# A change to a kernel

A Trainium2 kernel in Tile. Each change is traced through the code before it is run; then its result is given, and at the end why.

## The inputs

From the reference program:

~~~python
D_MODEL = 1024
BATCH = 1
SEQ = 512
DEPTH = 1
GRID_W = 64
CTX_LEN = 256
GLA_HEADS = 4
GLA_DK = 64
GLA_DV = 128
GLA_KEY = GLA_HEADS * GLA_DK
GLA_VAL = GLA_HEADS * GLA_DV
GLA_RANK = 16
GLA_CHUNK = 64
GATE_NORMALIZER = 16.0
POOL_WINDOWS = (2, 4, 8, 16)
POOL_GROUPS = 4
POOL_CH = 128
POOL_WIDTH = POOL_GROUPS * POOL_CH
N_BRANCHES = 2
N_EXPERTS = 16
D_EXPERT = 1024
EC_CAPACITY = 2
EPS = 1e-6
CTX_COLS = (GLA_KEY, GLA_VAL, GLA_RANK, GLA_RANK)
N_CTX_COLS = GLA_KEY + GLA_VAL + 2 * GLA_RANK
ALL_COLS = (N_CTX_COLS, GLA_KEY, GLA_VAL, POOL_WIDTH, N_BRANCHES * D_MODEL)
D_IN = N_CTX_COLS + GLA_KEY + GLA_VAL + POOL_WIDTH + N_BRANCHES * D_MODEL
DEPTH_2 = 2
HEAD_DIM = 64
ROPE_THETA = 10000.0
NORM_EPS = 1e-6
QUERY_BLOCK = 128
N_MEM = 256
SWA_HEADS = 8
SWA_KV_HEADS = 2
SWA_WINDOW = 128
NSA_HEADS = 8
NSA_KV_GROUPS = 2
NSA_CMP_BLOCK = 32
NSA_CMP_STRIDE = 16
NSA_SEL_BLOCK = 64
NSA_N_SEL = 16
NSA_WINDOW = 512
NSA_FORCE_BONUS = 1e4
MLA_HEADS = 8
N_BRANCH = 3
def setup_inputs(seed=0):
    out = dict(first_inputs(seed))
    for name, value in second_inputs(seed + 1).items():
        if name != "x":
            out[name + "_2"] = value
    return out
def setup_inputs(seed=0):
    import zlib
    import numpy as np
    out = dict(_drawn_inputs(seed))
    spreads = {}
    factors = {'ctx': 2.72,
     'c_ctx': 3.761,
     'norm1_g': 6.382,
     'norm2_g': 7.023,
     'b_decay': 6.935,
     'gla_norm_g': 8.0,
     'swa_sinks_2': 5.187,
     'nsa_pe_k_2': 8.0,
     'nsa_pe_v_2': 2.712,
     'mla_q_norm_2': 4.65,
     'mla_kv_norm_2': 2.802,
     'norm_xattn_2': 3.425}
    for name, (base, spread) in spreads.items():
        noise = np.random.default_rng([zlib.crc32(name.encode()), seed]).standard_normal(out[name].shape)
        drawn = base * np.exp(spread * noise) if base else spread * noise
        out[name] = jnp.asarray(drawn.astype(out[name].dtype))
    for name, factor in factors.items():
        out[name] = (out[name] * factor).astype(out[name].dtype)
    return out
~~~

## The kernel

This version passes the check below. Parts that the changes do not touch are left out, as marked.

~~~python
import concourse.bass as bass
import concourse.tile as tile
from concourse import mybir
F32 = mybir.dt.float32
F32R = mybir.dt.float32r
I32 = mybir.dt.int32
U8 = mybir.dt.uint8
AF = mybir.ActivationFunctionType
ALU = mybir.AluOpType
AX = mybir.AxisListType.X
P = 128
T = 512
NT = 4
CT = 256
D = 1024
ND = 8
EPS = 1e-6
NEG = -1e30
class Kern:
    def __init__(self, tc, a, out, probe=None):
        self.tc, self.nc, self.a, self.out = tc, tc.nc, a, out
        self.probe = probe or (lambda *args: None)
    def bank(self, tag, bufs):
        return self.psum.tile([P, 512], F32, tag=tag, name=tag, bufs=bufs)
    def hi_lo(self, src, hi, lo, scale=None):
        nc = self.nc
        if scale is None:
            nc.scalar.copy(hi, src)
            nc.vector.tensor_tensor(lo, src, hi.bitcast(F32), op=ALU.subtract)
        else:
            nc.scalar.activation(hi, src, AF.Copy, scale=scale)
            nc.vector.scalar_tensor_tensor(lo, src, scale, hi.bitcast(F32), op0=ALU.mult, op1=ALU.subtract)
    def wraw(self, src, r0, nk, c0, C):
        raw = self.wp.tile([P, self.WR], F32, tag="wr", name="wr", bufs=self.WRB)
        raw = raw[:, :nk * C].rearrange("p (k c) -> p k c", c=C)
        self.nc.sync.dma_start(raw, src[r0:r0 + nk * P, c0:c0 + C].rearrange("(k p) c -> p k c", p=P))
        return raw
    def wtiles(self, nk, C):
        hi = self.wp.tile([P, self.WR], F32R, tag="wh", name="wh", bufs=self.WHB)
        lo = self.wp.tile([P, self.WR], F32R, tag="wl", name="wl", bufs=self.WHB)
        return tuple(t[:, :nk * C].rearrange("p (k c) -> p k c", c=C) for t in (hi, lo))
    def wload(self, src, r0, nk, c0, C):
        raw = self.wraw(src, r0, nk, c0, C)
        hi, lo = self.wtiles(nk, C)
        self.hi_lo(raw, hi, lo)
        return hi, lo
    def mm3(self, ps, w, x, ks, start=True, stop=True):
        nc = self.nc
        n = len(ks)
        for i, (kw, kx) in enumerate(ks):
            nc.tensor.matmul(ps, w[0](kw), x[0](kx), start=start and i == 0, stop=False)
            nc.tensor.matmul(ps, w[0](kw), x[1](kx), start=False, stop=False)
            nc.tensor.matmul(ps, w[1](kw), x[0](kx), start=False, stop=stop and i == n - 1)
    def proj_T(self, ps, w, c, M, x, n0, N, nk, start=True, stop=True, k0=0):
        self.mm3(
            ps,
            tuple((lambda k, t=t: t[:, k, c:c + M]) for t in w),
            tuple((lambda k, t=t: t[:, k, n0:n0 + N]) for t in x),
            [(k, k0 + k) for k in range(nk)], start, stop,
        )
    def proj_tok(self, ps, w, c, C, x, n0, nk, start=True, stop=True, k0=0):
        nc = self.nc
        for k in range(nk):
            xh, xl = (t[:, k0 + k, n0:n0 + P] for t in x)
            wh, wl = (t[:, k, c:c + C] for t in w)
            nc.tensor.matmul(ps, xh, wh, start=start and k == 0, stop=False)
            nc.tensor.matmul(ps, xh, wl, start=False, stop=False)
            nc.tensor.matmul(ps, xl, wh, start=False, stop=stop and k == nk - 1)
    def sq_acc(self, acc, src, first, N):
        nc = self.nc
        if first:
            nc.scalar.activation(acc, src, AF.Square)
            return
        sq = self.sp.tile([P, 512], F32, tag="tm", name="sq", bufs=5)
        nc.scalar.activation(sq[:, :N], src, AF.Square)
        nc.vector.tensor_tensor(acc, acc, sq[:, :N], op=ALU.add)
    def rstd(self, acc, n, N, dst):
        nc = self.nc
        nt = N // P
        ps = self.bank(self.pst, 2)
        for t in range(nt):
            nc.tensor.matmul(ps[:, t:t + 1], acc[:, t * P:(t + 1) * P], self.ones[:, 0:1], start=True, stop=True)
        v, y, w = (self.sp.tile([P, 4], F32, tag="rs", name="rs", bufs=6)[:, :nt] for _ in range(3))
        nc.vector.tensor_scalar(v, ps[:, :nt], 1.0 / n, EPS, op0=ALU.mult, op1=ALU.add)
# ... lines 85 to 90 left out
        ps = self.bank(self.pst, 2)
        for t in range(nt):
            nc.tensor.matmul(ps[:, t * P:(t + 1) * P], y[:, t:t + 1].to_broadcast([P, P]), self.ident, start=True, stop=True)
        nc.scalar.copy(dst, ps[:, :N])
    def load_T(self, src, ntok, dst):
        nc = self.nc
        nt = ntok // P
        for t in range(nt):
            tm = self.cp.tile([P, D], F32, tag="tm", name="tm", bufs=4)
# ... lines 100 to 103 left out
        for k in range(ND):
            ps = self.bank("t", 2)
            for t in range(nt):
                nc.tensor.transpose(ps[:, t * P:(t + 1) * P], tms[t][:, k * P:(k + 1) * P], self.ident)
            (nc.scalar.copy if k % 2 else nc.vector.tensor_copy)(dst[:, k], ps[:, :ntok])
    def columns(self, name, parts):
        nc = self.nc
        n = sum(v.shape[0] // P for v in parts)
        rows = self.tmp("rows")[:, :P]
        cols = self.cst.tile([P, n], F32, name=name)
        r, offs = 0, []
# ... lines 115 to 119 left out
        ps = self.bank(self.pst, 2)
        nc.tensor.transpose(ps[:, :n], rows[:n, :], self.ident[:n, :n])
        nc.vector.tensor_copy(cols, ps[:, :n])
        return cols, offs
    def run(self):
        tc, nc, a = self.tc, self.nc, self.a
        with tc.tile_pool(name="cst", bufs=1) as self.cst:
            cst = self.cst
            self.pst = "t"
            self.xT = cst.tile([P, ND, T], F32, name="xT")
            self.ident = self.const("k_ident")
            self.ones = cst.tile([P, P], F32, name="ones")
            nc.vector.memset(self.ones, 1.0)
            self.block1()
            self.block2()
    def const(self, name, dt=F32, pool=None):
        src = self.a[name]
        t = (pool or self.cst).tile(list(src.shape), dt, name=name)
        self.nc.gpsimd.dma_start(t, src)
        return t
    def block1(self):
        tc, nc, a = self.tc, self.nc, self.a
        self.WR, self.WRB, self.WHB = 1024, 3, 2
        with tc.tile_pool(name="wp1", bufs=1) as self.wp, tc.tile_pool(name="b1", bufs=1) as self.sp, tc.tile_pool(name="dr1", bufs=1, space=bass.MemoryType.DRAM) as self.dram:
            with tc.tile_pool(name="psA", bufs=1, space=bass.MemoryType.PSUM) as self.psum:
                names = ["norm1_g", "norm2_g", "ada_b", "final_norm_g", "pool_scale", "gla_norm_g", "c", "c_ctx"]
                flat = [a[n] if len(a[n].shape) == 1 else a[n][0] for n in names]
                cols, off = self.columns("cols1", flat)
                self.c1 = {n: cols[:, o:o + v.shape[0] // P] for n, o, v in zip(names, off, flat)}
                self.mixer1()
        self.WR, self.WRB, self.WHB = 1024, 6, 4
        with tc.tile_pool(name="wpm", bufs=1) as self.wp, tc.tile_pool(name="moe", bufs=1) as self.sp:
            self.moe()
    def ada_first(self):
        nc, a, sp = self.nc, self.a, self.sp
        cc = sp.tile([P, 2, ND], F32, name="cc")
        th = sp.tile([P, 2, ND], F32, name="cth")
        for i, n in enumerate(("c", "c_ctx")):
            nc.scalar.activation(th[:, i], self.c1[n], AF.Tanh, scale=0.5)
            nc.vector.scalar_tensor_tensor(cc[:, i], th[:, i], 1.0, self.c1[n], op0=ALU.add, op1=ALU.mult)
        nc.vector.tensor_scalar(cc, cc, 0.5, None, op0=ALU.mult)
        self.cc = cc
        row = self.cp.tile([2, 2048], F32, name="adarow")
        w = a["ada_w"][0]
        for n in range(4):
            ps = self.bank("mm", 3)
            for q in range(4):
                if q % 2:
                    raw = self.wraw(w, q * 256, 2, n * 512, 512)
                else:
                    raw = self.cp.tile([P, 2, 512], F32, tag="aw", name="aw", bufs=3)
                    nc.sync.dma_start(raw, w[q * 256:q * 256 + 256, n * 512:n * 512 + 512].rearrange("(k p) c -> p k c", p=P))
                for i in range(2):
                    k = 2 * q + i
                    nc.tensor.matmul(ps[:2, :], cc[:, :, k], raw[:, i, :], start=k == 0, stop=k == ND - 1)
            nc.vector.tensor_copy(row[:, n * 512:(n + 1) * 512], ps[:2, :])
        ps = self.bank("t", 2)
        for m in range(16):
            nc.tensor.transpose(ps[:, 2 * m:2 * m + 2], row[:, m * P:(m + 1) * P], self.ident[:2, :2])
        ada = self.cst.tile([P, 2, 16], F32, name="ada01")
        b = self.c1["ada_b"][:, 0:16]
        for i in range(2):
            nc.vector.tensor_tensor(ada[:, i], ps[:, 0:32].rearrange("p (m i) -> p i m", i=2)[:, i], b, op=ALU.add)
        for i in range(2):
            s = ada[:, i, 8:16]
            nc.vector.scalar_tensor_tensor(s, s, 1.0, self.c1["norm1_g"], op0=ALU.add, op1=ALU.mult)
        return ada
    def ada_part(self, n):
        nc = self.nc
        w = self.a["ada_w"][0]
        if n == 0:
            self.ada = self.cst.tile([P, 32], F32, name="ada25")
        acc = self.tmp("adaacc")
        for q in range(4):
            raw = self.wraw(w, q * 256, 2, 2048 + n * 512, 512)
            for i in range(2):
                k = 2 * q + i
                if k == 0:
                    nc.vector.tensor_scalar(acc, raw[:, i, :], self.cc[:, 0, k:k + 1], None, op0=ALU.mult)
                else:
                    nc.vector.scalar_tensor_tensor(acc, raw[:, i, :], self.cc[:, 0, k:k + 1], acc, op0=ALU.mult, op1=ALU.add)
        ps = self.bank("t", 2)
        for m in range(4):
            nc.tensor.matmul(ps[:, m:m + 1], acc[:, m * P:(m + 1) * P], self.ones[:, 0:1], start=True, stop=True)
        c = slice(4 * n, 4 * n + 4)
        nc.vector.tensor_tensor(self.ada[:, c], ps[:, 0:4], self.c1["ada_b"][:, 16 + 4 * n:20 + 4 * n], op=ALU.add)
        if n == 1:
            self.gt1 = self.ada[:, 0:8]
        if n == 7:
            ada = self.ada
            self.gt1, self.sh2, self.a2, self.gt2 = (ada[:, 8 * i:8 * i + 8] for i in range(4))
            nc.vector.scalar_tensor_tensor(self.a2, self.a2, 1.0, self.c1["norm2_g"], op0=ALU.add, op1=ALU.mult)
    def modulated(self, x, N, a, sh, hi, lo):
        nc, sp = self.nc, self.sp
        acc = sp.tile([P, 512], F32, tag="acc", name="acc", bufs=1)[:, :N]
        for k in range(ND):
            self.sq_acc(acc, x[:, k], k == 0, N)
        r = sp.tile([P, 512], F32, tag="rstd", name="rstd", bufs=1)[:, :N]
        self.rstd(acc, D, N, r)
        for k in range(ND):
            u = sp.tile([P, 512], F32, tag="tm", name="u", bufs=5)[:, :N]
            nc.vector.scalar_tensor_tensor(u, x[:, k], a[:, k:k + 1], r, op0=ALU.mult, op1=ALU.mult)
            nc.scalar.activation(hi[:, k], u, AF.Identity, bias=sh[:, k:k + 1])
            nc.vector.scalar_tensor_tensor(lo[:, k], u, sh[:, k:k + 1], hi[:, k].bitcast(F32), op0=ALU.add, op1=ALU.subtract)
    def mixer1(self):
        tc, nc, a, sp = self.tc, self.nc, self.a, self.sp
        hx = tuple(sp.tile([P, ND, T], F32R, name=f"hx{i}") for i in range(2))
        og = tuple(sp.tile([P, 4, T], F32R, name=f"og{i}") for i in range(2))
        W = a["w_in"][0]
        self.xd = self.dram.tile([ND, P, T], F32, name="xd")
        self.ud = self.dram.tile([4, P, T], F32, name="ud")
        self.gd = [self.dram.tile([ND, P, T], F32, name=f"gd{j}") for j in range(2)]
        vt = self.xT[:, 0:6]
        with tc.tile_pool(name="gla0", bufs=1) as gp:
            kd = [gp.tile([P, T + CT], F32, name=f"kd{h}") for h in range(4)]
            rT = gp.tile([33, T + CT], F32, name="rT")
            nc.vector.memset(rT[32:33, :], 1.0)
            with tc.tile_pool(name="b1c", bufs=1, side="right") as cp:
                self.cp = cp
                x = cp.tile([P, ND, T], F32, name="x")
                cT = cp.tile([P, ND, CT], F32, name="cT")
                hc = tuple(cp.tile([P, ND, CT], F32R, name=f"hc{i}") for i in range(2))
                self.load_T(a["x"][0], T, x)
                self.load_T(a["ctx"][0], CT, cT)
                ada = self.ada_first()
                self.modulated(x, T, ada[:, 0, 8:16], ada[:, 0, 0:8], *hx)
                self.modulated(cT, CT, ada[:, 1, 8:16], ada[:, 1, 0:8], *hc)
                for k in range(ND):
                    nc.gpsimd.dma_start(self.xd[k], x[:, k])
                self.probe("h1", hx[0][:, 0].bitcast(F32))
                both = ((hx, 0, T), (hc, T, CT))
                w = self.wload(W, 0, ND, 768, 32)
                for x, o, N in both:
                    ps = self.bank("mm", 3)
                    self.proj_T(ps[:32, :N], w, 0, 32, x, 0, N, ND)
                    nc.vector.tensor_copy(rT[0:32, o:o + N], ps[:32, :N])
                for b in range(2):
                    w = self.wload(W, 0, ND, b * P, P)
                    for x, o, N in both:
                        ps = self.bank("mm", 3)
                        self.proj_T(ps[:, :N], w, 0, P, x, 0, N, ND)
                        for s in range(2):
                            src = ps[s * 64:s * 64 + 64, :N]
                            nc.scalar.copy(kd[2 * b + s][0:64, o:o + N], src)
                            nc.vector.tensor_copy(kd[2 * b + s][64:128, o:o + N], src)
                for c in range(2):
                    w = [self.wload(W, q * 512, 4, 256 + c * 256, 256) for q in range(2)]
                    for t in range(6):
                        x, n0 = (hx, t * P) if t < 4 else (hc, (t - 4) * P)
                        ps = self.bank("mm", 3)
                        for q in range(2):
                            self.proj_tok(ps[:, :256], w[q], 0, 256, x, n0, 4, start=q == 0, stop=q == 1, k0=4 * q)
                        (nc.scalar.copy if t % 2 else nc.vector.tensor_copy)(vt[:, t, c * 256:c * 256 + 256], ps[:, :256])
            with tc.tile_pool(name="gla", bufs=1) as gp:
                self.gla(gp, hx, kd, vt, rT, og)
                for c in range(ND):
                    for j in range(2):
                        w = self.wload(W, 0, ND, 2080 + j * D + c * P, P)
                        ps = self.bank("mm", 3)
                        self.proj_T(ps, w, 0, P, hx, 0, T, ND)
                        g = self.gate_tile()
                        nc.scalar.activation(g, ps, AF.Tanh, scale=0.5)
                        nc.sync.dma_start(self.gd[j][c], g)
                    if c < 6:
                        self.ada_part(c)
                    if c % 2:
                        w = self.wload(W, 0, ND, 1568 + (c // 2) * P, P)
                        ps = self.bank("mm", 3)
                        self.proj_T(ps, w, 0, P, hx, 0, T, ND)
                        u = self.gate_tile()
                        nc.scalar.copy(u, ps)
                        nc.sync.dma_start(self.ud[c // 2], u)
                self.probe("free_gla", None)
        with tc.tile_pool(name="pm", bufs=1) as mo:
            pm = tuple(mo.tile([P, 4, T], F32R, name=f"pm{i}") for i in range(2))
            with tc.tile_pool(name="mo", bufs=1) as mo:
                with tc.tile_pool(name="plp", bufs=1, side="right") as pp:
                    self.pool_branch(pp, pm)
                self.mixer1_out(mo, hx, og, pm)
    def gate_tile(self):
        return self.sp.tile([P, T], F32, tag="gate", name="gate", bufs=3)
    def mixer1_out(self, sp, hx, og, pm):
        nc, a = self.nc, self.a
        r2 = self.cst.tile([P, T], F32, name="r2")
        y0 = sp.tile([P, ND, T], F32, name="ya")
        y = hx
        for j, (ww, src) in enumerate((("w_gla_proj", og), ("w_pool_proj", pm))):
            for c in range(ND):
                if j == 0 and c in (2, 5):
                    self.ada_part(6 + c // 5)
                g = self.gate_tile()
                nc.sync.dma_start(g, self.gd[j][c])
                w = self.wload(a[ww][0], 0, 4, c * P, P)
                ps = self.bank("mm", 3)
                self.proj_T(ps, w, 0, P, src, 0, T, 4)
                if j == 0:
                    nc.vector.scalar_tensor_tensor(y0[:, c], g, 1.0, ps, op0=ALU.add, op1=ALU.mult)
                    continue
                t = self.tmp("yt")
                nc.vector.scalar_tensor_tensor(t, g, 1.0, ps, op0=ALU.add, op1=ALU.mult)
                nc.gpsimd.tensor_tensor(t, t, y0[:, c], op=ALU.add)
                self.hi_lo(t, y[0][:, c], y[1][:, c], scale=0.5)
        acc = self.sp.tile([P, 512], F32, tag="acc", name="acc", bufs=1)
        for j in range(ND):
            w = self.wload(a["w_out"][0], 0, ND, j * P, P)
            ps = self.bank("mm", 3)
            self.proj_T(ps, w, 0, P, y, 0, T, ND)
            t = self.tmp("xo")
            nc.sync.dma_start(t, self.xd[j])
            nc.vector.scalar_tensor_tensor(self.xT[:, j], ps, self.gt1[:, j:j + 1], t, op0=ALU.mult, op1=ALU.add)
            self.sq_acc(acc, self.xT[:, j], j == 0, T)
        self.rstd(acc, D, T, r2)
        self.r2 = r2
        self.probe("x1T", self.xT)
    def gla(self, gp, hx, kd, vt, rT, og):
        nc, a, sp = self.nc, self.a, self.sp
        W = a["w_in"][0]
        NC, NX = T // 64, CT // 64
        upb = gp.tile([33, 512], F32, name="upb")
# ... lines 339 to 343 left out
        smask = gp.tile([P, 2, T], U8, name="smask")
# ... lines 345 to 347 left out
        la = gp.tile([P, 6, 512], F32, name="la")
        for t in range(6):
            ps = self.bank("mm", 3)
            nc.tensor.matmul(ps, rT[:, t * P:(t + 1) * P], upb, start=True, stop=True)
            e = gp.tile([P, 512], F32, tag="E", name="e", bufs=2)
# ... lines 353 to 357 left out
        big = lambda tag, bufs=1: gp.tile([P, T], F32, tag=tag, name=tag, bufs=bufs)
        psq = None
        for h in range(4):
            b, s = divmod(h, 2)
            if s == 0:
# ... lines 363 to 366 left out
                for s2 in range(2):
                    qd = gp.tile([P, T], F32, tag="qd", name="qd", bufs=2)
# ... lines 369 to 372 left out
            qd = qs[s]
            hc = slice(h * P, h * P + P)
            q1, q2, k3 = big("q1", 2), big("q2", 2), big("k3", 2)
            k4 = gp.tile([P, T + CT], F32, tag="k4", name="k4", bufs=2)
            dec = gp.tile([P, NC + NX], F32, tag="dec", name="dec", bufs=2)
            for o, n in ((0, NT), (T, 2)):
                N = n * P
# ... lines 380 to 386 left out
                B, E, M = big("B", 2)[:, :N], big("E", 2)[:, :N], big("M", 2)[:, :N]
# ... lines 388 to 391 left out
                for d, last in ((0, 63), (1, 0)):
                    r = slice(64 * d, 64 * d + 64)
                    nc.vector.tensor_copy(dec[r, c0:c0 + 2 * n], E3[r, :, last])
                if o == 0:
                    nc.vector.tensor_tensor(q1, qd, E, op=ALU.mult)
                    for d, mid in ((0, 31), (1, 32)):
                        r = slice(64 * d, 64 * d + 64)
                        nc.vector.tensor_tensor(M3[r], B3[r], B3[r, :, mid:mid + 1].to_broadcast([64, 2 * n, 64]), op=ALU.subtract)
                    E = big("E", 2)[:, :N]
                    nc.scalar.activation(E, M, AF.Exp)
                    nc.vector.tensor_tensor(q2, qd, E, op=ALU.mult)
                    E = big("E", 2)[:, :N]
                    nc.scalar.activation(E, M, AF.Exp, scale=-1.0)
                    nc.vector.tensor_tensor(k3, kd[h][:, 0:T], E, op=ALU.mult)
                    M = big("M", 2)[:, :N]
                    M3 = M.rearrange("p (n c) -> p n c", c=64)
                for d, last in ((0, 63), (1, 0)):
                    r = slice(64 * d, 64 * d + 64)
                    nc.vector.tensor_tensor(M3[r], B3[r, :, last:last + 1].to_broadcast([64, 2 * n, 64]), B3[r], op=ALU.subtract)
                E = big("E", 2)[:, :N]
                nc.scalar.activation(E, M, AF.Exp)
                nc.vector.tensor_tensor(k4[:, o:o + N], kd[h][:, o:o + N], E, op=ALU.mult)
            k4t = gp.tile([P, 6, P], F32, tag="k4t", name="k4t", bufs=1)
            for g, n in ((0, 4), (4, 2)):
                ps = self.bank("t", 2)
                for i in range(n):
                    nc.tensor.transpose(ps[:, i * P:(i + 1) * P], k4[:, (g + i) * P:(g + i + 1) * P], self.ident)
                (nc.scalar.copy if g else nc.vector.tensor_copy)(
                    k4t[:, g:g + n], ps[:, :n * P].rearrange("p (t c) -> p t c", c=P))
            kv = gp.tile([P, NC + NX, P], F32, tag="kv", name="kv", bufs=1)
            kv4 = kv.rearrange("p (t s) c -> p t s c", s=2)
            for t0, n in ((0, 4), (4, 2)):
                for s in range(2):
                    r = slice(64 * s, 64 * s + 64)
                    ps = self.bank("s", 2)
                    for i in range(n):
# ... lines 428 to 430 left out
            S = self.xT[:, 6:8].rearrange("p a (b c) -> p (a b) c", c=P)
            Sc = gp.tile([P, P], F32, tag="Sc", name="Sc", bufs=1)
            def step(dst, src, n, r):
                nc.vector.scalar_tensor_tensor(dst[r], src[r], dec[r, n:n + 1], kv[r, n], op0=ALU.mult, op1=ALU.add)
            seq = []
            for d in range(2):
                r = slice(64 * d, 64 * d + 64)
                cn, xn = list(range(NC, NC + NX)), list(range(NC))
                if d:
# ... lines 440 to 451 left out
            A = None
            for d in range(2):
                ps = self.bank("s", 2)
                r = slice(64 * d, 64 * d + 64)
                for t in range(NT):
                    tt = slice(t * P, (t + 1) * P)
                    nc.tensor.matmul(ps[:, tt], k3[r, tt], q2[r, tt], start=True, stop=True)
                sc = big("A", 2)
# ... lines 460 to 463 left out
                else:
                    A = sc
# ... lines 466 to 472 left out
            for t in range(NT):
                tt = slice(t * P, (t + 1) * P)
                nc.tensor.matmul(ps[:, tt], vt[:, t, hc], A[:, tt], start=True, stop=True)
                for n in (2 * t, 2 * t + 1):
# ... lines 477 to 481 left out
            acc = sp.tile([P, 512], F32, tag="tm", name="oacc", bufs=5)
            nc.scalar.activation(acc, o, AF.Square)
            r = sp.tile([P, 512], F32, tag="rstd", name="rstd", bufs=1)
            self.rstd(acc, P, T, r)
            nc.vector.scalar_tensor_tensor(o, o, self.c1["gla_norm_g"][:, 0:1], r, op0=ALU.mult, op1=ALU.mult)
            nc.vector.tensor_tensor(o, o, sg, op=ALU.mult)
            self.hi_lo(o, og[0][:, h], og[1][:, h], scale=0.5)
    def pool_branch(self, pp, pm):
        nc, a = self.nc, self.a
        rows, cols = self.const("k_prow", pool=pp), self.const("k_pcol", pool=pp)
        for g in range(4):
            box = pp.tile([P, NT, T], F32R, tag="box", name="box", bufs=2)
# ... lines 494 to 498 left out
            icnt = pp.tile([P, T], F32, tag="icnt", name="icnt", bufs=2)
            nc.gpsimd.dma_start(icnt, a["k_icnt"][g:g + 1, :].to_broadcast([P, T]))
            u = pp.tile([P, T], F32, tag="u0", name="u0", bufs=2)
            nc.sync.dma_start(u, self.ud[g])
            pt = self.bank("t", 2)
            for t in range(NT):
                nc.tensor.transpose(pt[:, t * P:(t + 1) * P], u[:, t * P:(t + 1) * P], self.ident)
            ut = [pp.tile([P, T], F32R, tag=f"ut{i}", name="ut", bufs=2) for i in range(2)]
            self.hi_lo(pt, *ut)
            ps = self.bank("s", 2)
            for t in range(NT):
                for i in range(2):
                    nc.tensor.matmul(ps, ut[i][:, t * P:(t + 1) * P], box[:, t], start=t + i == 0, stop=t == NT - 1 and i == 1)
            m = pp.tile([P, T], F32, tag="pmn", name="pmn", bufs=1)
            nc.vector.tensor_tensor(m, ps, icnt, op=ALU.mult)
            nc.vector.tensor_tensor(m, m, u, op=ALU.subtract)
            self.probe(f"pool{g}", m)
            mh = [pp.tile([P, T], F32R, tag=f"mh{i}", name="mh", bufs=2) for i in range(2)]
# ... lines 517 to 519 left out
            self.mm3(ps, tuple((lambda k, t=t: t[:, 0, :]) for t in wg), ((lambda k: mh[0]), (lambda k: mh[1])), [(0, 0)])
            self.hi_lo(ps, pm[0][:, g], pm[1][:, g], scale=self.c1["pool_scale"][:, g:g + 1])
    def moe(self):
        tc, nc, a, sp = self.tc, self.nc, self.a, self.sp
        E, CAP = 16, 64
        cst = self.cst
        xT = self.xT
        hh = [sp.tile([P, NT, D], F32R, name=f"hh{i}") for i in range(2)]
        oh = sp.tile([P, NT, E * CAP], F32R, name="oh")
        ohT = sp.tile([P, E // 2, T], F32R, name="ohT")
        wgt = sp.tile([CAP, E], F32, name="wgt")
        aff = sp.tile([P, NT, E], F32, name="aff")
        with tc.tile_pool(name="moe0", bufs=1) as mp, tc.tile_pool(name="psB", bufs=1, space=bass.MemoryType.PSUM) as self.psum:
            self.sp = sp = mp
            h2 = mp.tile([P, ND, T], F32, name="h2")
            wr = mp.tile([P, ND, E], F32, name="wrt")
# ... lines 536 to 538 left out
            wr2 = mp.tile([P, ND, E], F32, name="wr2")
# ... lines 540 to 546 left out
            lgc = mp.tile([E, 1], F32, name="lgc")
            nc.vector.tensor_copy(lgc, psc[:E, 0:1])
            lg = mp.tile([E, T], F32, name="lg")
            nc.vector.tensor_tensor(lg, psr[:E, :], self.r2[:E, :], op=ALU.mult)
            nc.vector.tensor_scalar(lg, lg, lgc, None, op0=ALU.add)
            for k in range(ND):
                u = self.tmp("u")
                nc.vector.scalar_tensor_tensor(u, xT[:, k], self.a2[:, k:k + 1], self.r2, op0=ALU.mult, op1=ALU.mult)
                nc.scalar.activation(h2[:, k], u, AF.Identity, bias=self.sh2[:, k:k + 1])
            self.probe("h2T", h2)
            ps = self.bank("t", 2)
            for t in range(NT):
                nc.tensor.transpose(ps[:, t * E:(t + 1) * E], lg[:, t * P:(t + 1) * P], self.ident[:E, :E])
            s3 = ps[:, :NT * E].rearrange("p (t e) -> p t e", e=E)
            st = mp.tile([P, 2, NT], F32, name="affst")
# ... lines 562 to 569 left out
            for t in range(NT):
                nc.tensor.transpose(ps[:E, t * P:(t + 1) * P], aff[:, t, :], self.ident)
            aT = mp.tile([E, T], F32, name="aT")
            nc.vector.tensor_copy(aT, ps[:E, :])
            for i in range(CAP // 8):
                m8 = mp.tile([E, 8], F32, tag="m8", name="m8", bufs=2)
# ... lines 576 to 579 left out
            for t in range(NT):
                nc.tensor.transpose(ps[:, t * E:(t + 1) * E], aT[:, t * P:(t + 1) * P], self.ident[:E, :E])
            mk = mp.tile([P, NT, E], F32, name="mk")
            nc.vector.tensor_copy(mk, ps[:, :NT * E].rearrange("p (t e) -> p t e", e=E))
# ... lines 584 to 587 left out
            tot = mp.tile([P, NT, E], F32, name="tot")
            nc.vector.tensor_copy(tot, ps[:, 64:128].rearrange("p (t e) -> p t e", e=E))
            slot = mp.tile([P, NT, E], F32, name="slot")
# ... lines 591 to 601 left out
            for q in range(2):
                for t in range(NT):
                    ps = self.bank("s", 2)
                    for i in range(4):
                        k = 4 * q + i
                        nc.tensor.transpose(ps[:, i * P:(i + 1) * P], h2[:, k, t * P:(t + 1) * P], self.ident)
                    c = slice(q * 512, q * 512 + 512)
                    self.hi_lo(ps, hh[0][:, t, c], hh[1][:, t, c])
        with tc.tile_pool(name="moe1", bufs=1) as mp, tc.tile_pool(name="psC", bufs=1, space=bass.MemoryType.PSUM) as self.psum:
            xg = {}
            def gather(g):
                t4 = [mp.tile([P, 2, ND, P], F32R, tag="xg", name="xg", bufs=3) for _ in range(2)]
# ... lines 614 to 626 left out
            def slots():
                for p in range(E // 2):
                    ps = self.bank("sc", 1)
                    for t in range(NT):
                        nc.tensor.transpose(ps[:, t * P:(t + 1) * P], oh[:, t, p * P:(p + 1) * P].bitcast(F32), self.ident)
                    (nc.scalar.copy if p % 2 else nc.vector.tensor_copy)(ohT[:, p], ps)
                ps = self.bank("sc", 1)
# ... lines 634 to 641 left out
            def product(src, x, tag):
                pss = []
                for h in range(2):
                    ps = self.bank(tag, 2)
                    for q in range(4):
                        whole_words = q == 3
                        w = self.wraw(src, q * 256, 2, h * 512, 512)
                        if not whole_words:
                            w2 = self.wtiles(2, 512)
                            self.hi_lo(w, *w2)
                        for k in range(2):
                            last = q == 3 and k == 1
                            if whole_words:
                                nc.tensor.matmul(ps, x(2 * q + k).bitcast(F32), w[:, k, :], start=False, stop=last)
                                continue
                            for i in range(2):
                                nc.tensor.matmul(ps, x(2 * q + k), w2[i][:, k, :], start=q + k + i == 0, stop=last and i == 1)
                    pss.append(ps)
                return pss
            def whole(ps, tag):
                b = mp.tile([CAP, 512], F32, tag="half", name="half", bufs=2)
                nc.scalar.copy(b, ps[64:128, :])
                s = mp.tile([CAP, 512], F32, tag=tag, name=tag, bufs=2 if tag == "gs" else 1)
                nc.vector.tensor_tensor(s, ps[0:64, :], b, op=ALU.add)
                return s
            aTs, ys = {}, {}
            def up(e):
# ... lines 669 to 671 left out
                for h in range(2):
                    g = whole(gps[h], "gs")
                    u = whole(ups[h], "us")
                    th = mp.tile([CAP, 512], F32, tag="th", name="th", bufs=1)
# ... lines 676 to 678 left out
                    for i in range(4):
                        f = 4 * h + i
                        nc.tensor.transpose(psT[:, f * CAP:(f + 1) * CAP], g[:, i * P:(i + 1) * P], self.ident[:CAP, :CAP])
                t = mp.tile([P, ND, P], F32R, tag="aT", name="aT", bufs=2)
                self.hi_lo(psT.rearrange("p (k s) -> p k s", s=CAP), t[:, :, 0:CAP], t[:, :, CAP:P], scale=0.5)
                aTs[e] = t
            def down(e):
# ... lines 686 to 688 left out
                if s == 0:
                    ys[p] = tuple(mp.tile([P, D], F32R, tag=f"y{i}", name=f"y{i}", bufs=2) for i in range(2))
                r = slice(64 * s, 64 * s + 64)
                for h in range(2):
                    y = whole(yps[h], "gs")
                    c = slice(h * 512, h * 512 + 512)
                    nc.vector.tensor_scalar(y, y, wgt[:, e:e + 1], None, op0=ALU.mult)
                    nc.scalar.copy(ys[p][0][r, c], y)
                    nc.vector.tensor_tensor(ys[p][1][r, c], y, ys[p][0][r, c].bitcast(F32), op=ALU.subtract)
            def scatter(ps_):
                for k in range(ND):
                    ps = self.bank("sc", 1)
                    n = 0
                    for p in ps_:
                        for i in range(2):
                            nc.tensor.matmul(ps, ys[p][i][:, k * P:(k + 1) * P], ohT[:, p, :], start=n == 0, stop=n == 2 * len(ps_) - 1)
                            n += 1
                    nc.vector.scalar_tensor_tensor(xT[:, k], ps, self.gt2[:, k:k + 1], xT[:, k], op0=ALU.mult, op1=ALU.add)
            gather(0)
            for e in range(E + 1):
                if e < E:
                    if e % 4 == 2 and e + 2 < E:
                        gather(e // 4 + 1)
                    up(e)
# ... lines 713 to 719 left out
    def unit(self, name, dt=F32R):
        return self.sp.tile([P, 512], dt, tag="un", name=name, bufs=self.NU)
    def tmp(self, name, dt=F32):
        return self.sp.tile([P, 512], dt, tag="tm", name=name, bufs=5)
    def block2(self):
# ... lines 725 to 727 left out
        with (
            tc.tile_pool(name="cst2", bufs=1) as self.cst,
            tc.tile_pool(name="wp2", bufs=1) as self.wp,
            tc.tile_pool(name="b2", bufs=1) as self.sp,
            tc.tile_pool(name="dr2", bufs=1, space=bass.MemoryType.DRAM) as self.dram,
            tc.tile_pool(name="psD", bufs=1, space=bass.MemoryType.PSUM) as self.psum,
        ):
# ... lines 735 to 738 left out
            for k in range(ND):
                nc.vector.scalar_tensor_tensor(xs[k], xs[k], self.c1["final_norm_g"][:, k:k + 1], r, op0=ALU.mult, op1=ALU.mult)
            self.probe("xb", self.xT)
            for l in range(2):
                self.layer(l)
            self.finish(self.xT, self.cf)
    def constants2(self):
        nc, a, cst = self.nc, self.a, self.cst
        names = ["norm_mix_2", "norm_xattn_2", "norm_mem_2", "norm_ffn_2", "mla_q_norm_2", "mla_kv_norm_2"]
        parts = [a[n][l] for l in range(2) for n in names] + [a["norm_final_2"]]
# ... lines 749 to 754 left out
        self.sink = cst.tile([P, 16], F32, name="sink")
        nc.gpsimd.dma_start(self.sink, a["swa_sinks_2"].rearrange("l h -> (l h)").unsqueeze(0).to_broadcast([P, 16]))
        self.nsink = cst.tile([P, 16], F32, name="nsink")
        nc.vector.tensor_scalar(self.nsink, self.sink, -1.0, None, op0=ALU.mult)
        def rounded(name):
            r = cst.tile([P, 256], F32R, name=name + "r")
            t = self.tmp(name)[:, :256]
            nc.gpsimd.dma_start(t, a[name])
            nc.vector.tensor_copy(r, t)
            return r
        self.identr = cst.tile([P, P], F32R, name="identr")
        nc.vector.tensor_copy(self.identr, self.ident)
        self.mask = rounded("k_mask")
        rot = rounded("k_rot").rearrange("p (n c) -> p n c", c=P)
        self.rot32f = cst.tile([32, 32], F32, name="rot32f")
# ... lines 770 to 778 left out
        BIG = 12582912.0
        self.rope_t = []
        for i in range(2):
# ... lines 782 to 784 left out
            for q, add in ((1, 0.25), (0, 0.0)):
                k = self.tmp("k")
                r = self.tmp("r")
                nc.vector.tensor_scalar(k, ang, 1.0 / (2 * 3.141592653589793), add, op0=ALU.mult, op1=ALU.add)
                nc.vector.tensor_scalar(k, k, BIG, None, op0=ALU.add)
# ... lines 790 to 796 left out
                t = cst.tile([P, T], F32, name=f"rope{i}{q}")
# ... lines 798 to 802 left out
    def norm_units(self, xs, g, n, N=512):
        nc = self.nc
        acc = self.sp.tile([P, 512], F32, tag="acc", name="acc", bufs=1)[:, :N]
        for k, x in enumerate(xs):
            if k == 0:
                nc.scalar.activation(acc, x, AF.Square)
            else:
                sq = self.tmp("sq")[:, :N]
                nc.scalar.activation(sq, x, AF.Square)
                nc.vector.tensor_tensor(acc, acc, sq, op=ALU.add)
        r = self.sp.tile([P, 512], F32, tag="rstd", name="rstd", bufs=1)[:, :N]
        self.rstd(acc, n, N, r)
        if g is None:
            return r
        hi, lo = [], []
        for k, x in enumerate(xs):
            t = self.tmp("nu")
            h, l = self.unit("nh"), self.unit("nl")
            nc.vector.scalar_tensor_tensor(t, x, g[:, k:k + 1], r, op0=ALU.mult, op1=ALU.mult)
# ... lines 822 to 825 left out
    def memory(self):
        nc, a = self.nc, self.a
        self.memd = self.dram.tile([P, 4, 512], F32, name="memd")
        ms = [self.unit("mt", F32) for _ in range(4)]
        for k in range(ND):
            ps = self.bank("mm", 2)
            for t in range(2):
                if k % 4 == 0:
                    tms = tms + [self.unit("mtm", F32)] if t else [self.unit("mtm", F32)]
                    nc.sync.dma_start(tms[t], a["mem_2"][0, t * P:(t + 1) * P, k * P:k * P + 512])
                nc.tensor.transpose(ps[:, t * P:(t + 1) * P], tms[t][:, (k % 4) * P:(k % 4 + 1) * P], self.ident)
            (nc.scalar.copy if k % 2 else nc.vector.tensor_copy)(ms[k // 2][:, (k % 2) * 256:(k % 2) * 256 + 256], ps[:, :256])
        xs = [ms[k // 2][:, (k % 2) * 256:(k % 2) * 256 + 256] for k in range(ND)]
        r = self.norm_units(xs, None, D, 256)
        for i in range(4):
            m3 = ms[i].rearrange("p (k t) -> p k t", k=2)
            nc.vector.tensor_tensor(m3, m3, r.unsqueeze(1).to_broadcast([P, 2, 256]), op=ALU.mult)
            nc.sync.dma_start(self.memd[:, i], ms[i])
    def mmT(self, ps, w, c, M, x, ks, start=True, stop=True, w0=0):
        nc = self.nc
        n = len(ks)
        for i, k in enumerate(ks):
            wh, wl = (t[:, w0 + i, c:c + M] for t in w)
            nc.tensor.matmul(ps, wh, x[0][k], start=start and i == 0, stop=False)
            nc.tensor.matmul(ps, wh, x[1][k], start=False, stop=False)
            nc.tensor.matmul(ps, wl, x[0][k], start=False, stop=stop and i == n - 1)
    def block128(self, src, c0, x, nk=ND, tag="mm"):
        w = self.wload(src, 0, nk, c0, P)
        ps = self.bank(tag, 2)
        self.mmT(ps, w, 0, P, x, range(nk))
        return ps
    def rope(self, ps, i, rows=P):
        nc = self.nc
        cos, sin, rot = self.rope_t[i]
        hi, lo = self.sp.tile([P, 512], F32R, tag="qn", name="qn", bufs=4), self.sp.tile([P, 512], F32R, tag="qn", name="qn", bufs=4)
# ... lines 861 to 863 left out
        nc.tensor.matmul(pr, rot, lo, start=False, stop=True)
        t1, t2 = self.tmp("t1"), self.tmp("t2")
        nc.vector.tensor_tensor(t1, ps, cos, op=ALU.mult)
        nc.vector.tensor_tensor(t2, pr, sin, op=ALU.mult)
        nc.gpsimd.tensor_tensor(t1, t1, t2, op=ALU.add)
        return t1, hi, lo
    def q_stack(self, q, s, scale):
        nc = self.nc
        st = self.unit("qst")
        r, o = slice(64 * s, 64 * s + 64), slice(64 - 64 * s, 128 - 64 * s)
        nc.scalar.activation(st[r], q[r], AF.Copy, scale=scale)
        nc.vector.scalar_tensor_tensor(st[o], q[r], scale, st[r].bitcast(F32), op0=ALU.mult, op1=ALU.subtract)
        return st
    def k_stack(self, k, s):
        nc = self.nc
        kh, kl = self.unit("kh"), self.unit("kl")
        r, o = slice(64 * s, 64 * s + 64), slice(64 - 64 * s, 128 - 64 * s)
        nc.scalar.copy(kh[r], k[r])
        nc.scalar.copy(kh[o], k[r])
        nc.vector.tensor_tensor(kl[r], k[r], kh[r].bitcast(F32), op=ALU.subtract)
        nc.vector.tensor_tensor(kl[o], k[r], kh[r].bitcast(F32), op=ALU.subtract)
        return kh, kl
    def v_stack(self, ps, nt=NT):
# ... lines 887 to 899 left out
    def stats(self, name, n=4):
        return self.sp.tile([P, n], F32, tag=name, name=name, bufs=4)
    def ptile(self, name="p"):
        return self.sp.tile([P, 512], F32, tag="p", name=name, bufs=4)
    def flip(self, blocks):
        nc = self.nc
        n = len(blocks) * P
        pt = self.bank("pt", 2)
        for i, b in enumerate(blocks):
            nc.tensor.transpose(pt[:, i * P:(i + 1) * P], b, self.ident)
        hi = self.sp.tile([P, 512], F32R, tag="ph", name="ph", bufs=3)
        lo = self.sp.tile([P, 512], F32R, tag="pl", name="pl", bufs=3)
        self.hi_lo(pt[:, :n], hi[:, :n], lo[:, :n])
        return hi, lo
    def causal(self, passes, v, O, gate=None, start=True, stop=True):
# ... lines 915 to 917 left out
        for u in range(2):
            for t in (2 * u, 2 * u + 1):
                N = (t + 1) * P
# ... lines 921 to 932 left out
            for t in (2 * u, 2 * u + 1):
                N = (t + 1) * P
# ... lines 935 to 949 left out
    def windowed(self, q, k, v, O, h):
# ... lines 951 to 965 left out
        for t in range(NT):
            N = P if t == 0 else 256
# ... lines 968 to 973 left out
        for t in range(NT):
            N = P if t == 0 else 256
# ... lines 976 to 985 left out
    def combine(self, O, h, oc):
        nc = self.nc
        s = h % 2
        r, o = slice(64 * s, 64 * s + 64), slice(64 - 64 * s, 128 - 64 * s)
        t = self.tmp("cb")
        nc.scalar.copy(t[r], O[o])
        nc.vector.tensor_tensor(oc[r], O[r], t[r], op=ALU.add)
    def heads(self, each):
        out = ([], [])
        oc = None
        for h in range(8):
            O = self.bank("o", 2)
            each(h, O)
            if h % 2 == 0:
                oc = self.sp.tile([P, 512], F32, tag="oc", name="oc", bufs=2)
# ... lines 1001 to 1008 left out
    def layer(self, l):
        nc, a, xT, g = self.nc, self.a, self.xT, self.g2[l]
        W = a["w_in_2"][l]
        xs = [xT[:, k] for k in range(ND)]
        h = self.norm_units(xs, g["norm_mix_2"], D)
        xd = self.dram.tile([ND, P, 512], F32, name=f"xd{l}")
# ... lines 1015 to 1021 left out
        def swa(hd, O):
            if hd % 2 == 0:
                q = self.rope(self.block128(W, hd * 64, h), 0)[0]
                for s in range(2):
                    qs[hd + s] = self.q_stack(q, s, 0.125)
            self.windowed(qs.pop(hd), ks[hd // 4], va[hd // 4], O, l * 8 + hd)
# ... lines 1028 to 1051 left out
        latd = self.dram.tile([5, P, 512], F32, name=f"lat{l}")
# ... lines 1053 to 1074 left out
        for b in (1, 2):
            d = self.dram.tile([ND, P, 512], F32, name=f"gd{l}{b}")
# ... lines 1077 to 1079 left out
        def stored(d):
            def load(c):
                t = self.sp.tile([P, 512], F32, tag="gt", name="gl", bufs=3)
                nc.sync.dma_start(t, d[c])
                return t
            return load
# ... lines 1086 to 1092 left out
        def mla(hd, O):
            if hd % 4 == 0:
                self.mla_heads(l, hd, ql, kl, kp, hq)
            (qh, ql_), (kh, kl_), v = hq.pop(hd)
            self.causal([(qh[0:96], kh[0:96]), (qh[0:96], kl_[0:96]), (ql_[0:96], kh[0:96])], v, O)
# ... lines 1098 to 1111 left out
    def gate(self, W, h, b, c):
        t = self.sp.tile([P, 512], F32, tag="gt", name="gt", bufs=3)
        self.nc.scalar.activation(t, self.block128(W, 2744 + b * D + c * P, h), AF.Tanh, scale=0.5)
        return t
    def branch(self, l, b, gate, o):
        nc, xT = self.nc, self.xT
        W = self.a[("w_br_a_2", "w_br_b_2", "w_br_c_2")[b]][l]
# ... lines 1119 to 1134 left out
    def misc(self, W, h):
        nc = self.nc
        raw = self.wp.tile([P, self.WR], F32, tag="wr", name="wr", bufs=self.WRB)[:, :512].rearrange("p (k c) -> p k c", c=64)
        for c0, c1, s0 in ((0, 32, 2712), (32, 56, 2048)):
            nc.sync.dma_start(raw[:, :, c0:c1], W[:, s0:s0 + c1 - c0].rearrange("(k p) c -> p k c", p=P))
        nc.gpsimd.memset(raw[:, :, 56:64], 0.0)
        w = self.wp.tile([P, self.WR], F32R, tag="wh", name="wh", bufs=self.WHB).rearrange("p (k c) -> p k c", c=P)
        self.hi_lo(raw, w[:, :, 0:64], w[:, :, 64:128])
        ps = self.bank("mm", 2)
# ... lines 1144 to 1152 left out
        gate = self.sp.tile([P, NT, 24], F32, tag="ng", name="ng", bufs=1)
# ... lines 1154 to 1167 left out
    def compress(self, l, W, h):
        nc, a = self.nc, self.a
        bd = [[self.sp.tile([P, 64], F32R, tag=f"bd{g}{z}", name="bd", bufs=1) for z in range(2)] for g in range(2)]
# ... lines 1171 to 1175 left out
        for i in range(2):
            ps = self.block128(W, 1280 + i * P, h)
            x = self.sp.tile([P, 528], F32, tag="cx", name="cx", bufs=1)
# ... lines 1179 to 1185 left out
            w2 = self.sp.tile([64, 64], F32, tag="w2", name="w2", bufs=2)
# ... lines 1187 to 1190 left out
            z = self.sp.tile([64, 65], F32, tag="cz", name="cz", bufs=2)
            th = self.sp.tile([64, 64], F32, tag="cth", name="cth", bufs=2)
# ... lines 1193 to 1210 left out
    def cmp_probs(self, ps, gate, gr):
        nc = self.nc
        B = [P, NT, 4, 32]
# ... lines 1214 to 1229 left out
    def mla_heads(self, l, h0, ql, kl, kp, out):
# ... lines 1231 to 1238 left out
        ps = self.bank("mm", 2)
        self.mmT(ps, wpe, 0, P, ql, range(3))
        q = self.rope(ps, 1)[0]
        pe = self.sp.tile([P, 512], F32R, tag="qn", name="peh", bufs=4), self.sp.tile([P, 512], F32R, tag="qn", name="pel", bufs=4)
# ... lines 1243 to 1253 left out
        raw = self.wraw(a["mla_w_kv_b_2"][l], 0, 2, h0 * P, 512)
# ... lines 1255 to 1277 left out
    def mem_kv(self, l):
        nc, a, g = self.nc, self.a, self.g2[l]["norm_mem_2"]
        W = a["w_xkv_2"][l]
# ... lines 1281 to 1309 left out
    def cross(self, l, kv):
# ... lines 1311 to 1314 left out
        for hd in range(4):
# ... lines 1316 to 1341 left out
            O = self.bank("o", 2)
# ... lines 1343 to 1355 left out
    def ffn(self, l):
        nc, a, xT = self.nc, self.a, self.xT
        F = 2816
# ... lines 1359 to 1381 left out
    def finish(self, x, g):
        nc, sp = self.nc, self.sp
        acc = sp.tile([P, 512], F32, tag="acc", name="acc", bufs=1)
        for k in range(ND):
            self.sq_acc(acc, x[:, k], k == 0, T)
        r = sp.tile([P, 512], F32, tag="rstd", name="rstd", bufs=1)
# ... lines 1388 to 1398 left out
def constants():
# ... lines 1400 to 1435 left out
    return {
# ... lines 1437 to 1446 left out
        "k_iota": np.tile(np.arange(1, 65, dtype=f), (P, 1)),
        "k_sut": (i[:, None] < i[None, :]).astype(f),
    }
def kernel(**inputs):
# ... lines 1451 to 1455 left out
    for name, v in {**inputs, **constants()}.items():
        v = np.ascontiguousarray(v)
        arrays[f"in_{name}"] = v
        aps[name] = nc.dram_tensor(f"in_{name}", v.shape, mybir.dt.from_np(v.dtype), kind="ExternalInput").ap()
    out = nc.dram_tensor("out_0", (1, T, D), F32, kind="ExternalOutput").ap()
# ... lines 1461 to 1465 left out
~~~

## The check

Each version is built for the chip and then run in the instruction-level simulator with its race detector on. The run must end, and the outputs must be finite and agree with the reference within bounds. A version can fail by a data race, a semaphore race, a deadlock, NaN or inf, wrong values, a read of memory that it has not written, or a refusal by the build. The simulator fills memory that was never written with NaN and refuses most reads of bytes that still belong to an earlier tile. Tile gives a tile its slot at its first write; tiles of one tag take their slots in the order in which the code first writes them, while other ready work may be reordered; a deadlock over slots is found when the kernel is built. The race detector takes semaphore waits and drains, with what follows from them, as order. Queue order serves between TensorE's matmuls and transposes, except in the row-tile case below; on another engine it does not order a compute instruction's write after an earlier compute instruction's read, whatever the distance. It also counts as data races, when nothing orders them, two engines on one PSUM bank and 32-partition quadrant, reads included; two matmuls from different row tiles of one tiling mode into one bank and quadrant; and two Pool instructions in which different Q7 cores both read or both write the same 16 partitions, the cores being counted from each operand's start partition. A wait on an engine's compute instruction covers its earlier compute instructions. Most reads of SBUF or PSUM bytes last written under another tensor's name are refused, padding included.

## Change 1, to the kernel above

~~~diff
--- before.py
+++ after.py
@@ -159,8 +159,9 @@
             nc.vector.scalar_tensor_tensor(cc[:, i], th[:, i], 1.0, self.c1[n], op0=ALU.add, op1=ALU.mult)
         nc.vector.tensor_scalar(cc, cc, 0.5, None, op0=ALU.mult)
         self.cc = cc
-        row = self.cp.tile([2, 2048], F32, name="adarow")
         w = a["ada_w"][0]
+        ada = self.cst.tile([P, 2, 16], F32, name="ada01")
+        b = self.c1["ada_b"]
         for n in range(4):
             ps = self.bank("mm", 3)
             for q in range(4):
@@ -172,26 +173,27 @@
                 for i in range(2):
                     k = 2 * q + i
                     nc.tensor.matmul(ps[:2, :], cc[:, :, k], raw[:, i, :], start=k == 0, stop=k == ND - 1)
-            nc.vector.tensor_copy(row[:, n * 512:(n + 1) * 512], ps[:2, :])
-        ps = self.bank("t", 2)
-        for m in range(16):
-            nc.tensor.transpose(ps[:, 2 * m:2 * m + 2], row[:, m * P:(m + 1) * P], self.ident[:2, :2])
-        ada = self.cst.tile([P, 2, 16], F32, name="ada01")
-        b = self.c1["ada_b"][:, 0:16]
-        for i in range(2):
-            nc.vector.tensor_tensor(ada[:, i], ps[:, 0:32].rearrange("p (m i) -> p i m", i=2)[:, i], b, op=ALU.add)
-        for i in range(2):
-            s = ada[:, i, 8:16]
-            nc.vector.scalar_tensor_tensor(s, s, 1.0, self.c1["norm1_g"], op0=ALU.add, op1=ALU.mult)
+            row = self.cp.tile([2, 512], F32, tag="adarow", name="adarow", bufs=2)
+            nc.vector.tensor_copy(row, ps[:2, :])
+            ps = self.bank("t", 2)
+            for m in range(4):
+                nc.tensor.transpose(ps[:, 2 * m:2 * m + 2], row[:, m * P:(m + 1) * P], self.ident[:2, :2])
+            c = slice(4 * n, 4 * n + 4)
+            for i in range(2):
+                d = ada[:, i, c]
+                nc.vector.tensor_tensor(d, ps[:, 0:8].rearrange("p (m i) -> p i m", i=2)[:, i], b[:, c], op=ALU.add)
+                if n > 1:
+                    nc.vector.scalar_tensor_tensor(d, d, 1.0, self.c1["norm1_g"][:, 4 * n - 8:4 * n - 4], op0=ALU.add, op1=ALU.mult)
         return ada
-    def ada_part(self, n):
+    def ada_part(self, n, sp):
         nc = self.nc
         w = self.a["ada_w"][0]
         if n == 0:
             self.ada = self.cst.tile([P, 32], F32, name="ada25")
-        acc = self.tmp("adaacc")
+        acc = sp.tile([P, 512], F32, tag="adaacc", name="adaacc", bufs=1)
         for q in range(4):
-            raw = self.wraw(w, q * 256, 2, 2048 + n * 512, 512)
+            raw = sp.tile([P, 2, 512], F32, tag="aw", name="aw", bufs=3)
+            nc.sync.dma_start(raw, w[q * 256:q * 256 + 256, 2048 + n * 512:2560 + n * 512].rearrange("(k p) c -> p k c", p=P))
             for i in range(2):
                 k = 2 * q + i
                 if k == 0:
@@ -253,7 +255,9 @@
                     ps = self.bank("mm", 3)
                     self.proj_T(ps[:32, :N], w, 0, 32, x, 0, N, ND)
                     nc.vector.tensor_copy(rT[0:32, o:o + N], ps[:32, :N])
+                self.ada_part(0, cp)
                 for b in range(2):
+                    self.ada_part(1 + b, cp)
                     w = self.wload(W, 0, ND, b * P, P)
                     for x, o, N in both:
                         ps = self.bank("mm", 3)
@@ -263,6 +267,7 @@
                             nc.scalar.copy(kd[2 * b + s][0:64, o:o + N], src)
                             nc.vector.tensor_copy(kd[2 * b + s][64:128, o:o + N], src)
                 for c in range(2):
+                    self.ada_part(3 + c, cp)
                     w = [self.wload(W, q * 512, 4, 256 + c * 256, 256) for q in range(2)]
                     for t in range(6):
                         x, n0 = (hx, t * P) if t < 4 else (hc, (t - 4) * P)
@@ -280,8 +285,6 @@
                         g = self.gate_tile()
                         nc.scalar.activation(g, ps, AF.Tanh, scale=0.5)
                         nc.sync.dma_start(self.gd[j][c], g)
-                    if c < 6:
-                        self.ada_part(c)
                     if c % 2:
                         w = self.wload(W, 0, ND, 1568 + (c // 2) * P, P)
                         ps = self.bank("mm", 3)
@@ -305,8 +308,8 @@
         y = hx
         for j, (ww, src) in enumerate((("w_gla_proj", og), ("w_pool_proj", pm))):
             for c in range(ND):
-                if j == 0 and c in (2, 5):
-                    self.ada_part(6 + c // 5)
+                if j == 0 and c in (1, 3, 5):
+                    self.ada_part(5 + c // 2, sp)
                 g = self.gate_tile()
                 nc.sync.dma_start(g, self.gd[j][c])
                 w = self.wload(a[ww][0], 0, 4, c * P, P)
~~~

### Trace

1. Hunks in order.
 - `ada_first`, head: `row` [2,2048] goes; `ada` moves to the front; `b` becomes the whole `ada_b` view.
 - `ada_first`, loop: per `n`, a `row` [2,512] (tag `adarow`, bufs 2), one bank of tag `t`, four transposes, then adds and, for `n > 1`, the scale by `norm1_g`.
 - `ada_part`: takes a pool `sp`; `acc` has tag `adaacc`, bufs 1; weights load into tag `aw`, bufs 3, instead of `wr`.
 - `mixer1`: parts 0, then `1 + b`, then `3 + c`, all from `cp`.
 - The gla loop loses `ada_part(c)`.
 - `mixer1_out`: parts `5 + c // 2` at c in (1, 3, 5), from the pool `mo`.

2. Does `ada_first` fill the same 16 columns with the same values? At n=0, bank `mm` holds rows 0:2, both conditions, for outputs 0..511. `row` copies all 512. Transpose m puts row[:, 128m:128m+128] in ps[:, 2m:2m+2], so column 2m+i is condition i, block m. The view `"p (m i) -> p i m"` of ps[:, 0:8] at `[:, i]` gives columns i, 2+i, 4+i, 6+i: four values against `ada[:, i, 0:4]` and `b[:, 0:4]`. n=2 gives c = 8:12 with `norm1_g[:, 0:4]`; n=3 gives 12:16 with 4:8. The old code scaled 8:16 by columns 0:8. Values agree, and n=0,1 stay unscaled as shifts.

3. Is the rebinding of `ps` harmful? `ps = self.bank("t", 2)` comes after `tensor_copy(row, ps[:2, :])`, and the next n binds a fresh `mm` bank. Each transpose reads a written range of `row`; `ident[:2, :2]` matches K=2. All transposes into the bank start at row 0, so no second row tile appears. The later matmuls in the same tag reuse the bank through Tile's slot release. DVE reads only columns 0:8, which the four transposes write. No unwritten byte is read.

4. In-place `d`: `tensor_tensor(d, ...)` then `scalar_tensor_tensor(d, d, ...)`, both on VectorE. The Trainium skill, on VectorE, says that its drain does not make a read-after-write safe without a semaphore; these are tracked tile accesses, for which Tile emits the wait. Tile likewise orders the later reads by `modulated`.

5. Are all eight parts run once, in a usable order? Part 0 stands before the b loop; b=0,1 give 1,2; c=0,1 give 3,4. In `mixer1_out`, c=1 gives 5+0=5, c=3 gives 6, c=5 gives 7. Part 0 creates `self.ada` in `cst` before any other writes it, so it outlives `cp`. Part 1 sets `gt1` to columns 0:8; part 7 resets it to the same view and makes `a2` from columns 16:24, written by parts 4 and 5. First use of `gt1` is in the `w_out` loop, after j=0; `sh2`, `a2` and `gt2` serve in `moe`. Nothing printed reads them earlier.

6. Do the `ada_part` inputs exist at the new places? `self.cc` is in `b1`, written by `ada_first`, which runs before part 0. `self.c1` and `self.ones` are set before. The slice `2048 + n * 512:2560 + n * 512` is 512 wide, as was the `wraw` slice; n=7 ends at 6144 = 6·1024. Shape [P,2,512] matches `raw[:, i, :]`. The matmul reads `acc` as F32 against `ones`, as before.

7. Could the tags lock? In `cp`, tag `aw` is first written by `ada_first` at q=0,2 for four n, then by parts 0..4, four loads each. Part 0: loads q=0,1,2 take three slots, q=3 waits for the slot whose two VectorE ops finish. Those ops need `acc`, free once the previous part's four matmuls have run; these need a `t` bank, freed by the reads of an earlier `t` tile. Each wait points to earlier code: no cycle. The first `aw` use in `ada_first` is freed by its matmuls. In `mo` three `aw` slots of its own serve parts 5 to 7. The `wr` ring only loses users. `adarow` with two slots: n=2 waits for n=0's transposes, also earlier.

8. Is a `cp` or `mo` tile used past its pool? Parts 0..4 finish with `acc` and `raw` inside the `cp` block; only `self.ada` leaves. In `mixer1_out` the parameter named `sp` is the inner `mo`, open throughout. The region of `mo` was other pools' earlier; every new `cp` or `mo` tile is wholly written by DMA, by `tensor_copy` or by the k==0 `tensor_scalar` before a read, under its own name.

9. Space in the `cp` phase. `cst`: 16384+512+512+384+128+128+2048 = 20096. `wp1`: 12288+8192+8192 = 28672. `b1`: hx 32768, og 16384, tm 10240, acc and rstd 4096, gate 6144, rs 192, cc and cth 128 = 69952. `gla0`: 12288+3072 = 15360. Old `cp`: 16384+8192+16384+16384+8192+12288 = 77824, sum 211904 against about 208 KiB. New `cp`: adarow 8192 becomes 4096 and adaacc adds 2048, so 209856. It shrinks.

10. Space in the `pm` phase, where `mo` grows by 2048+12288 = 14336 while `plp` is nested inside. 20096+28672+69952 = 118720; pm 16384; ya 16384; growth 14336: 165824. Printed `plp`: box 16384, icnt 4096, u0 4096, ut 8192, pmn 2048, mh 8192 = 43008. Total 208832, leaving about 4,000. Outside are `k_prow` and `k_pcol`, whose shapes are left out, and anything in the omitted lines of `pool_branch`. The loaded group weight is indexed `t[:, 0, :]` as a `wtiles` result would be; its lines are left out too. Step 9's old sum bounds unseen `b1` and `cst` tiles to about 1 KiB, if all pools there are counted whole. The printed bytes fit; the remainder cannot be formed.

11. Race on removed work: the gla loop loses `ada_part`, with no manual semaphore attached. PSUM banks stay at mm 3, t 2, s 2, pv 1 = 8 of 8. The Trainium skill's PSUM page requires keeping two engines off one bank and quadrant; each ADA bank is read only after its matmuls, through tile dependencies, and two live tiles never share a bank. VectorE instructions take one PSUM input each.

12. Weighing: indices, order, lifetimes and values close. The riskiest new access is the `aw`/`adaacc` set in `mo`, beside `plp`; the printed tiles total 208832 of about 212,800, so a refusal for space is the leading residual risk. For data, the riskiest is `ada[:, i, c]` with the sliced `norm1_g`, closed by `4 * n - 8:4 * n - 4`. The forecast is a pass.

Verdict before the run: it passes the check (chance of passing: 84 in 100).

### Result

The version passed the check.

## Why change 1 passed

A near version was refused by the build:

~~~text
ValueError: Not enough space for pool "b1c" with 80 kb per partition, max_allocated=0 in MemoryType.SB. There was 76.90625 kb per partition left
  Pool allocated at kernel.py:238
  line 1464, in kernel: Kern(tc, aps, out).run()
  line 126, in run: with tc.tile_pool(name="cst", bufs=1) as self.cst:
~~~

From that version to this one:

~~~diff
--- before.py
+++ after.py
@@ -160,6 +160,7 @@
         nc.vector.tensor_scalar(cc, cc, 0.5, None, op0=ALU.mult)
         self.cc = cc
-        row = self.cp.tile([2, 2048], F32, name="adarow")
         w = a["ada_w"][0]
+        ada = self.cst.tile([P, 2, 16], F32, name="ada01")
+        b = self.c1["ada_b"]
         for n in range(4):
             ps = self.bank("mm", 3)
@@ -173,15 +174,15 @@
                     k = 2 * q + i
                     nc.tensor.matmul(ps[:2, :], cc[:, :, k], raw[:, i, :], start=k == 0, stop=k == ND - 1)
-            nc.vector.tensor_copy(row[:, n * 512:(n + 1) * 512], ps[:2, :])
-        ps = self.bank("t", 2)
-        for m in range(16):
-            nc.tensor.transpose(ps[:, 2 * m:2 * m + 2], row[:, m * P:(m + 1) * P], self.ident[:2, :2])
-        ada = self.cst.tile([P, 2, 16], F32, name="ada01")
-        b = self.c1["ada_b"][:, 0:16]
-        for i in range(2):
-            nc.vector.tensor_tensor(ada[:, i], ps[:, 0:32].rearrange("p (m i) -> p i m", i=2)[:, i], b, op=ALU.add)
-        for i in range(2):
-            s = ada[:, i, 8:16]
-            nc.vector.scalar_tensor_tensor(s, s, 1.0, self.c1["norm1_g"], op0=ALU.add, op1=ALU.mult)
+            row = self.cp.tile([2, 512], F32, tag="adarow", name="adarow", bufs=2)
+            nc.vector.tensor_copy(row, ps[:2, :])
+            ps = self.bank("t", 2)
+            for m in range(4):
+                nc.tensor.transpose(ps[:, 2 * m:2 * m + 2], row[:, m * P:(m + 1) * P], self.ident[:2, :2])
+            c = slice(4 * n, 4 * n + 4)
+            for i in range(2):
+                d = ada[:, i, c]
+                nc.vector.tensor_tensor(d, ps[:, 0:8].rearrange("p (m i) -> p i m", i=2)[:, i], b[:, c], op=ALU.add)
+                if n > 1:
+                    nc.vector.scalar_tensor_tensor(d, d, 1.0, self.c1["norm1_g"][:, 4 * n - 8:4 * n - 4], op0=ALU.add, op1=ALU.mult)
         return ada
     def ada_part(self, n, sp):
@@ -190,5 +191,5 @@
         if n == 0:
             self.ada = self.cst.tile([P, 32], F32, name="ada25")
-        acc = sp.tile([P, 512], F32, tag="adaacc", name="adaacc", bufs=2)
+        acc = sp.tile([P, 512], F32, tag="adaacc", name="adaacc", bufs=1)
         for q in range(4):
             raw = sp.tile([P, 2, 512], F32, tag="aw", name="aw", bufs=3)
~~~

The change adds one cost to `cp`, the `adaacc` tile of parts 0 to 4, and halves the bytes of the row. Pool `b1c` has little slack.

In the near version it held `x` 16384, `cT` 8192, `hc` 16384, `tm` 16384, `aw` 12288, `adarow` [2, 2048] 8192 and `adaacc` at `bufs=2` 4096. That is 81920 bytes, the message's 80 kb, against 76.90625 kb (78752 bytes) left.

Two lines differ in size. `row = self.cp.tile([2, 512], F32, tag="adarow", name="adarow", bufs=2)` costs 4096 instead of 8192, and `bufs=1` on `adaacc` saves 2048. The pool is then 75776 bytes, 2976 under what was left. By count, the row alone gives 77824 and fits, while `bufs=1` alone gives 79872 and does not; neither was run.

The smaller row needs the vector computed in quarters. `c = slice(4 * n, 4 * n + 4)` and `[:, 4 * n - 8:4 * n - 4]` give each quarter the same `ada_b` and `norm1_g` columns as before. One `adaacc` slot serves since each part's four matmuls have no wait on a later part.

The deciding rule is the message's: a pool must fit in the bytes left per partition. The sizes come from the code.

On a chip. No chip run of this version is shown, and a pass in the simulator leaves that open.

The trace in hindsight. Step 9 decided it: 211904 before, 209856 after, so the phase shrinks. The message leaves 78752 bytes for `b1c`; with the step's printed tiles, 134080, that makes 212832, about 208 KiB, so no unseen tiles show. Steps 2 and 7 close the values and the slot order. Step 10 rested on left-out lines (`k_prow`, `k_pcol` and part of `pool_branch`), and the pass settles that doubt: the `mo` growth of 14336 fits. Step 12 placed the main space risk in `mo`, whereas the near version's run shows the limit met in `b1c`, which step 9 had already summed.

To carry over. When work with its own buffers is moved into a nearly full SBUF pool, add up that pool in bytes, counting a [2, 2048] tile at its full 8192 bytes per partition and each tag times its `bufs`. When a tile is shrunk by splitting a loop, check that the bias and scale slices follow the same index.
